# A change to a kernel

A Trainium2 kernel in raw Bass. Each change is traced through the code before it is run; then its result is given, and at the end why.

## The inputs

From the reference program:

~~~python
D_MODEL = 1024
BATCH = 1
SEQ = 256
DEPTH = 1
DILATED_PATTERNS = ((128, 1), (512, 4), (2048, 16))
N_GROUPS = len(DILATED_PATTERNS)
HEADS_PER_GROUP = 4
N_HEADS_A = N_GROUPS * HEADS_PER_GROUP
HEAD_DIM = 128
QKV_WIDTH = N_HEADS_A * HEAD_DIM
ATTN_OUT = HEADS_PER_GROUP * HEAD_DIM
CONV_DIM = D_MODEL
CONV_WIDTH = 31
D_FF = 2816
FFN_CONV_WIDTH = 3
N_BUCKETS = 32
MAX_DISTANCE = 2048
IN_WIDTH = 3 * QKV_WIDTH + 2 * CONV_DIM + 2 * D_MODEL
RMS_EPS = 1e-6
LN_EPS = 1e-5
NEG_INF = -1e30
CHUNK = 64
Q_BLOCK = 128
D_A = D_MODEL // 2
N_A = 64
H_A = D_A // N_A
LORA_W = max(32, int(round(1.8 * D_A ** 0.5 / 32)) * 32)
LORA_A = max(32, int(round(1.8 * D_A ** 0.5 / 32)) * 32)
LORA_G = max(32, int(round(0.6 * D_A ** 0.8 / 32)) * 32)
LNX_EPS = 64e-5
D_B = D_MODEL // 2
HD_B = 64
H_B = D_B // HD_B
D_FF_2 = ((8 * D_MODEL // 3 + 255) // 256) * 256
SHIFT_COLS = 3 * D_A + LORA_W + LORA_A + LORA_G
FOX_COLS = 3 * D_B + H_B
_drawn_inputs = setup_inputs
def setup_inputs(seed=0):
    out = dict(first_inputs(seed))
    for name, value in second_inputs(seed + 1).items():
        if name != "x":
            out[name + "_2"] = value
    return out
def setup_inputs(seed=0):
    import zlib
    import numpy as np
    out = dict(_drawn_inputs(seed))
    spreads = {}
    factors = {'b_gate': 7.942,
     'conv_ln_b': 3.286,
     'ffn_conv_b': 3.199,
     'ffn1_norm_2': 4.361,
     'mix_norm_2': 3.067,
     'rwkv_w_up_2': 8.0,
     'rwkv_a0_2': 8.0,
     'rwkv_k_k_2': 53.776,
     'rwkv_k_a_2': 6.026,
     'rwkv_lnx_g_2': 33.593,
     'rwkv_lnx_b_2': 64.0,
     'fox_f_bias_2': 2.793,
     'fox_q_norm_2': 8.0,
     'fox_k_norm_2': 8.0,
     'ffn2_norm_2': 4.808}
    for name, (base, spread) in spreads.items():
        noise = np.random.default_rng([zlib.crc32(name.encode()), seed]).standard_normal(out[name].shape)
        drawn = base * np.exp(spread * noise) if base else spread * noise
        out[name] = __import__('jax').numpy.asarray(drawn.astype(out[name].dtype))
    for name, factor in factors.items():
        out[name] = (out[name] * factor).astype(out[name].dtype)
    return out
~~~

## The kernel

This version passes the check below. Parts that the changes do not touch are left out, as marked.

~~~python
import math
from contextlib import ExitStack
import numpy as np
import concourse.bass as bass
from concourse import mybir
F32 = mybir.dt.float32
F32R = mybir.dt.float32r
ALU = mybir.AluOpType
ACT = mybir.ActivationFunctionType
AX = mybir.AxisListType
P = 128
T = 256
TT = T // P
D = 1024
NT = D // P
# ... lines 16 to 27 left out
FPAIRS = FT // 2
# ... lines 29 to 39 left out
RING = 3
# ... lines 41 to 62 left out
    def value(self, name):
        return self.count.get(name, 0)
    def one(self, name):
        self.count[name] = self.count.get(name, 0) + 1
        return 1
def block_pair(nc, inp, out, scratch, shifted):
    ctx = ExitStack()
    with ctx:
        S = Signals(nc, ctx)
        def sb(name, shape, dt=F32):
            return ctx.enter_context(nc.sbuf_tensor(name, shape, dt))
        bank = [ctx.enter_context(nc.psum_tensor(f"bank{b}", [P, 512], F32)) for b in range(8)]
# ... lines 75 to 77 left out
        X_hi, X_lo = sb("X_hi", [P, NT, T], F32R), sb("X_lo", [P, NT, T], F32R)
        Y_hi, Y_lo = sb("Y_hi", [P, NT, T], F32R), sb("Y_lo", [P, NT, T], F32R)
        x = sb("x", [P, NT, T])
        sq = sb("sq", [P, 4, 512])
        ident, ones, head_ones = sb("ident", [P, P]), sb("ones", [P, P]), sb("head_ones", [P, P])
        par = sb("par", [P, 5 * P])
        eps = sb("eps", [P, 4])
        rcol, rstd, diag = sb("rcol", [P, 4]), sb("rstd", [P, T]), sb("diag", [P, TT, P])
        ARENA = 18700
        arena = sb("arena", [P, ARENA])
        def region(at, *shape):
            n = int(np.prod(shape))
            assert at + n <= ARENA
            v = arena[:, at:at + n]
            if len(shape) == 2:
                v = v.rearrange("p (a b) -> p a b", a=shape[0])
            if len(shape) == 3:
                v = v.rearrange("p (a b c) -> p a b c", a=shape[0], b=shape[1])
            return v
        def flat(v):
            return v.rearrange("p a b -> p (a b)")
        def pairs(b):
            return bank[b][:, :].rearrange("p (m t) -> p m t", m=2)
        def over(v, n):
            return v[:, None, :].to_broadcast([P, n, v.shape[1]])
        rows, staged = {}, []
        def stage(name, group, row, ap, lo=0):
            rows[name] = group * P + row
            staged.append((group, row, lo, ap))
        at = 0
# ... lines 108 to 114 left out
        at = 0
# ... lines 116 to 128 left out
        at = 2 * P
        for name in ("ffn_conv_w", "conv_dw_w"):
            v = inp[name].rearrange("a k (r c) -> (a k r) c", c=P)
            first, done = at, 0
            while done < v.shape[0]:
                n = min(P - at % P, v.shape[0] - done)
                stage(name, at // P, at % P, v[done:done + n, :])
                at, done = at + n, done + n
            rows[name] = first
        assert at <= 5 * P
        def col(name, t=0, lo=0, hi=P):
            return par[lo:hi, rows[name] + t:rows[name] + t + 1]
# ... lines 141 to 170 left out
        A_END = len(chunks)
        def feed_forward(gate, val, down):
            b0 = len(chunks)
# ... lines 174 to 198 left out
        ffn_at = {}
# ... lines 200 to 202 left out
        B0 = len(chunks)
# ... lines 204 to 222 left out
        ffn_at[2] = feed_forward(lambda i: gate_source(2, i), lambda i: val_source(2, i),
                                 lambda i: down_source(2, i))
        TOTAL = len(chunks)
        LAYER_ENDS = (A_END, ffn_at[1], B0, ffn_at[2], TOTAL)
# ... lines 227 to 231 left out
        v_t = region(6144, TT, QKV)
        c_pad = region(9216, NT, PAD + T)
        s_t = region(9216, 2, 768)
        pT = region(9216 + 1536, 768)
        conv = region(11520, NT, T)
        gate_a = region(13568, NT, T)
        bias_t = region(15616, GROUPS * HPG, T)
        gate_c = sq[:, :, :].rearrange("p q (m t) -> p (q m) t", m=2)
        mixed_a = region(3072, NT, T)
# ... lines 241 to 243 left out
        x_in = region(0, TT, D)
        par_in = region(2048, 5, P)
        u_t = region(0, 2, 2 * T)
        acc = region(1024, 2, 2, T)
        act_t, f_t = region(2048, 2 * T), region(2560, 2 * T)
# ... lines 249 to 255 stand in the diff
        r_s, k_s, v_s = region(6144, HT, T), region(7168, HT, T), region(8192, HT, T)
        kk, rate = region(9216, HT, T), region(10240, HT, T)
# ... lines 258 to 271 left out
        fv = region(8192, TT, HALF)
# ... lines 273 to 281 left out
        bank_of, reads, times = {}, {}, [0] * 3
# ... lines 283 to 336 left out
        def ar_part(k):
            return ar.rearrange("p (c t) (k s) -> p t c k s", c=NCH, k=2)[:, :, :, k, :]
# ... lines 339 to 350 stand in the diff
            def all_to_tokens(src, b):
                for c in range(NCH):
# ... lines 353 to 357 left out
            def head_sums(src):
                for tt in range(TT):
# ... lines 360 to 364 left out
            def turn_factors(src, b):
                for t in range(HT):
                    for tt in range(TT):
                        mm = pe.transpose(bank[b + t // 2][:, t % 2 * T + tt * P:t % 2 * T + (tt + 1) * P],
                                          src[:, 2 * tt + t // 2, t % 2 * P:(t % 2 + 1) * P], ident[:])
# ... lines 370 to 377 stand in the diff
                mm = pe.matmul(bank[6 + t // 2][:, t % 2 * T:t % 2 * T + T], lora_w[0:32, 0, t * P:(t + 1) * P],
                               lora_act[0:32, 0, :], start=True, stop=True)
# ... lines 380 to 384 left out
            columns(B0 + 2)
            columns(B0 + 3)
            pe.wait_ge(S["kk_squared"], 1)
            pe.wait_ge(S["rstd"], state["rstd"])
# ... lines 389 to 579 left out
        def act_mixer(told, act, a, split, square, root, spread, state):
# ... lines 581 to 594 left out
            for ready, b, dst, gain, name in (("decay_in", 6, dec, "rwkv_w0_2", "decay_read"),
                                              ("rate_in", 4, rate, "rwkv_a0_2", "rate_read")):
                act.wait_ge(S[ready], 1)
                for t in range(HT):
                    done = name or "act_step"
                    a.activation(dst[:, t, :], bank[b + t // 2][:, t % 2 * T:t % 2 * T + T], ACT.Sigmoid,
                                 bias=col(gain, t)).then_inc(S[done], told.one(done))
# ... lines 602 to 606 left out
            a.activation(head_col, bank[3][:, 256:272], ACT.Sqrt, bias=eps[:, 3:4], scale=1.0).then_inc(
# ... lines 608 to 617 left out
            a.activation(z, z, ACT.Ln, bias=ones[32:32 + NH, 0:1], scale=1.0).then_inc(
                S["forget_log"], told.one("forget_log"))
            split(B0 + 7)
            act.wait_ge(S["sums"], 1)
            a.activation(flat(dec_prev), flat(dec_prev), ACT.Exp).then_inc(S["decays"], told.one("decays"))
            a.activation(flat(dec), flat(dec_inv), ACT.Exp).then_inc(S["decays"], told.one("decays"))
            a.activation(flat(dec_inv), flat(dec_inv), ACT.Exp, scale=-1.0).then_inc(S["decays"], told.one("decays"))
# ... lines 625 to 630 left out
            for n in range(1, LEVELS + 1):
# ... lines 632 to 637 left out
                if n >= 4:
                    m = B_FOX + n
                    act.wait_ge(S["chunk_used"], m + 1)
# ... lines 641 to 643 left out
                    v[1].then_inc(S[f"bank{bank_of[m]}_read"], 1)
# ... lines 645 to 653 left out
            for k, (src, e) in enumerate(((fq, 0), (fk, 0), (y_t, 2))):
# ... lines 655 to 657 left out
                if k == 0:
                    for m in range(B_FOX, B_FOX + 4):
                        act.wait_ge(S[f"bank{bank_of[m]}_read"], reads[m])
                a.activation(flat(late_sq), flat(src), ACT.Square).then_inc(S["late_squared"], told.one("late_squared"))
                act.wait_ge(S["head_sums"], k + 2)
                a.activation(head_col, bank[3][:, 256:272], ACT.Sqrt, bias=eps[:, e:e + 1], scale=1.0 / HD).then_inc(
                    S["head_root"], told.one("head_root"))
                split(B_GA + k + 2)
            for it in range(FUNITS + 1):
# ... lines 667 to 680 left out
                if it == 2:
                    act.wait_ge(S["y_ready"], 1)
                    a.activation(Y_hi[:, 0:HT, :], y_t, ACT.Copy).then_inc(S["y_hi"], told.one("y_hi"))
                if it:
                    t, i = divmod(it - 1, TT)
                    act.wait_ge(S["f_pv_done"], it)
                    a.activation(Y_hi[:, HT + t, i * P:(i + 1) * P], bank[7][:, 0:P], ACT.Copy).then_inc(
                        S["f_out_hi"], told.one("f_out_hi"))
            for n in range(B_FP, ffn_at[2]):
                split(n + 2)
                if n == B_FP:
                    for g, lo in ((gate_2a, 0), (gate_2b, 4)):
                        for m in range(B_GA + lo, B_GA + lo + 4):
                            act.wait_ge(S[f"bank{bank_of[m]}_read"], reads[m])
                        a.activation(flat(g), flat(g), ACT.Sigmoid).then_inc(S["gate_2"], told.one("gate_2"))
                for p in ((0, 1) if n == B_WO - 1 else (2, 3) if n == B_WO else ()):
                    act.wait_ge(S["mixed"], 4 + p + 1)
                    a.activation(X_hi[:, 2 * p:2 * p + 2, :], gate_2a[:, 2 * p:2 * p + 2, :], ACT.Copy).then_inc(
                        S["mixed_hi"], told.one("mixed_hi"))
        def dve_mixer(told, dve, v, split, diagonals, out_bank, state):
# ... lines 701 to 704 left out
            v.tensor_scalar(q_gain, col("fox_q_norm_2"), HD ** -0.5, None, ALU.mult).then_inc(
# ... lines 706 to 740 left out
            v.tensor_scalar(nabs, z, -1.0, None, ALU.mult).then_inc(S["dve_step"], told.one("dve_step"))
# ... lines 742 to 746 left out
            for t in range(HT):
                v.tensor_scalar(kk[:, t, :], k_s[:, t, :], col("rwkv_k_k_2", t), None, ALU.mult).then_inc(
# ... lines 749 to 759 left out
            dve.wait_ge(S["sums"], told.value("sums"))
# ... lines 761 to 776 left out
            v.tensor_scalar(z, z, 0.0, None, ALU.min).then_inc(S["dve_step"], told.one("dve_step"))
            dve.wait_ge(S["dve_step"], told.value("dve_step"))
            v.tensor_tensor(nabs, nabs, z, ALU.subtract).then_inc(S["dve_step"], told.one("dve_step"))
# ... lines 780 to 786 left out
                v.tensor_tensor(o, o, bank[4 + f][:, :], ALU.mult).then_inc(S["dve_step"], told.one("dve_step"))
# ... lines 788 to 793 left out
            v.tensor_tensor(flat(k_s), flat(k_s), flat(early), ALU.mult).then_inc(S["dve_step"], told.one("dve_step"))
            dve.wait_ge(S["dve_step"], told.value("dve_step"))
            v.tensor_tensor(flat(rate), flat(rate), flat(kk), ALU.mult).then_inc(S["dve_step"], told.one("dve_step"))
# ... lines 797 to 842 left out
            v.tensor_tensor(xt_inv, m_b[:, :, 0:CHUNK], over(levels[:, 0, :], NCH * HT), ALU.mult).then_inc(
                S["dve_step"], told.one("dve_step"))
            dve.wait_ge(S["dve_step"], told.value("dve_step"))
            v.tensor_tensor(xt_inv, xt_inv, over(eye[:], NCH * HT), ALU.add).then_inc(
                S["xt_first"], told.one("xt_first"))
            dve.wait_ge(S["xt_first"], told.value("xt_first"))
            for n in range(1, LEVELS + 1):
                for f in range(2):
                    v.tensor_tensor(half_n[:, f, :].rearrange("p (u s) -> p u s", u=8),
                                    m_b[:, 8 * f:8 * f + 8, 0:CHUNK], over(levels[:, n, :], 8), ALU.mult).then_inc(
# ... lines 853 to 870 left out
                    v.tensor_tensor(state_t, state_t, src, ALU.add).then_inc(S["dve_step"], told.one("dve_step"))
# ... lines 872 to 902 left out
            for it in range(FUNITS + 1):
# ... lines 904 to 932 left out
                if it == 1:
                    for t in range(HT):
                        v.tensor_scalar(y_t[:, t, :], y_t[:, t, :], col("rwkv_lnx_g_2", t),
                                        col("rwkv_lnx_b_2", t), ALU.mult, ALU.add).then_inc(
# ... lines 937 to 944 left out
                if it == 3:
                    dve.wait_ge(S["y_hi"], 1)
                    v.tensor_tensor(Y_lo[:, 0:HT, :], y_t, Y_hi[:, 0:HT, :].bitcast(F32), ALU.subtract).then_inc(
                        S["y_lo"], told.one("y_lo"))
                    dve.wait_ge(S["y_lo"], told.value("y_lo"))
                if it:
                    t, i = divmod(it - 1, TT)
                    dve.wait_ge(S["f_out_hi"], it)
                    v.tensor_tensor(Y_lo[:, HT + t, i * P:(i + 1) * P], bank[7][:, 0:P],
                                    Y_hi[:, HT + t, i * P:(i + 1) * P].bitcast(F32), ALU.subtract).then_inc(
                        S["f_out_lo"], told.one("f_out_lo"))
                    dve.wait_ge(S["f_out_lo"], told.value("f_out_lo"))
            for n in range(B_FP, ffn_at[2]):
                split(n + 2)
                if n == B_FP:
                    dve.wait_ge(S["gate_2"], 1)
                    dve.wait_ge(S["chunk_used"], B_FP)
                    for p in range(4):
                        o = gate_2a[:, 2 * p:2 * p + 2, :]
                        v.tensor_tensor(o, o, pairs(p), ALU.mult).then_inc(S["dve_step"], told.one("dve_step"))
                        dve.wait_ge(S["dve_step"], told.value("dve_step"))
                ps = (0, 1) if n == B_WO - 1 else (2, 3) if n == B_WO else ()
                for p in ps:
                    dve.wait_ge(S["gate_2"], 2)
                    dve.wait_ge(S["chunk_used"], B_WO)
                    ga, gb = gate_2a[:, 2 * p:2 * p + 2, :], gate_2b[:, 2 * p:2 * p + 2, :]
                    v.tensor_tensor(gb, gb, pairs(4 + p), ALU.mult).then_inc(S["dve_step"], told.one("dve_step"))
# ... lines 972 to 980 left out
        def _(sp):
            told = Count()
            def load(n, slot, parts):
                if n >= RING:
                    sp.wait_ge(S["w_lo"], n - 2)
                for src, c0 in parts:
                    k, c = src.shape[1], src.shape[2]
                    dst = raw[slot][:, :].rearrange("p (k c) -> p k c", k=k)[:, :, c0:c0 + c]
                    sp.dma_start(dst, src).then_inc(S[f"w_landed{slot}"], 16)
# ... lines 990 to 997 left out
            sp.wait_ge(S["out_stored"], 16 * 2 * TT)
# ... lines 999 to 1006 left out
        def _(pool):
# ... lines 1008 to 1023 left out
            g.memset(ones[:], 1.0).then_inc(S["pool_step"], told.one("pool_step"))
# ... lines 1025 to 1056 left out
        def _(act):
# ... lines 1058 to 1060 left out
            def split(n):
                if n >= TOTAL:
                    return
                slot = n % RING
                act.wait_ge(S[f"w_landed{slot}"], landed[n])
                if n > 2:
                    act.wait_ge(S["chunk_used"], n - 2)
                a.activation(w_hi[slot][:, :], raw[slot][:, :], ACT.Copy).then_inc(S["w_hi"], told.one("w_hi"))
            def square(p, source):
                if 4 * state["norm"] + p - 3 > 0:
                    act.wait_ge(S["sq_used"], 4 * state["norm"] + p - 3)
                a.activation(sq[:, p, :], source, ACT.Square).then_inc(S["sq_ready"], told.one("sq_ready"))
            def root(e):
                a.activation(small[:, 61:62], ones[:, 0:1], ACT.Sqrt)
                act.wait_ge(S["sq_used"], 4 * state["norm"] + 4)
                a.activation(rcol[:, 2:4], bank[3][:, 256:258], ACT.Sqrt, bias=eps[:, e:e + 1],
                             scale=1.0 / D).then_inc(S["column"], told.one("column"))
                act.wait_ge(S["column"], told.value("column"))
                state["norm"] += 1
            def spread():
                state["spread"] += 1
                act.wait_ge(S["spread"], state["spread"])
                a.activation(rstd[:], bank[3][:, 0:T], ACT.Copy).then_inc(S["rstd"], told.one("rstd"))
                act.wait_ge(S["rstd"], told.value("rstd"))
            def x_scaled(gain, ahead):
                for p in range(4):
                    act.wait_ge(S["x_updated"], 4 * state["upd"] + p + 1)
# ... lines 1088 to 1093 stand in the diff
                split(ahead)
                spread()
            def post_norm(last):
                for p in range(4):
                    if p < 3:
                        act.wait_ge(S["pair_summed"], 3 * LAYER_ENDS.index(last) + p + 1)
                    else:
# ... lines 1101 to 1107 stand in the diff
                act.dma_start(par_in[row:row + n, group, lo:lo + c], ap).then_inc(S["par_landed"], 16)
            act.dma_start(heads[0:BUCKETS, 0:GROUPS * HPG], inp["rel_bias"]).then_inc(S["rel_landed"], 16)
            split(0)
# ... lines 1111 to 1113 left out
            x_scaled("norm_mix_pre", 2)
            def feed(k):
                b0, before = ffn_at[k], FPAIRS * state["ffn"]
                state["ffn"] += 1
                def taps(side, i, done):
                    for m in range(2):
                        a.activation(acc[:, side, m, :], u_t[:, side, m * T:m * T + T], ACT.Identity,
                                     bias=tap_bias(side, i, m), scale=tap(side, i, m, 2)).then_inc(
# ... lines 1122 to 1135 left out
                def f_part(i):
                    act.wait_ge(S["f_ready"], before + i + 1)
                    if i >= 2:
                        act.wait_ge(S["chunk_used"], b0 + 3 * i - 1)
                    a.activation(flat(Y_hi[:, 2 * (i % 2):2 * (i % 2) + 2, :]), f_t, ACT.Copy).then_inc(
# ... lines 1141 to 1159 left out
            for n in range(A_GA):
                if n:
                    split(n + 2)
                if n < A_QKV and n % 2 == 1:
                    act.wait_ge(S[f"bank{bank_of[n]}_read"], reads[n])
# ... lines 1165 to 1167 left out
                if n >= A_QKV + 12:
                    j = n - A_QKV - 12
                    act.wait_ge(S["chunk_used"], n + 1)
# ... lines 1171 to 1174 left out
            for it in range(UNITS + 1):
# ... lines 1176 to 1193 left out
                if it == 1:
                    act.wait_ge(S["mean_summed"], 1)
                    a.activation(rcol[:, 2:4], bank[3][:, 256:258], ACT.Copy, scale=1.0 / D).then_inc(
                        S["column"], told.one("column"))
                    act.wait_ge(S["column"], told.value("column"))
# ... lines 1199 to 1204 left out
                if it:
                    j, i = divmod(it - 1, TT)
                    act.wait_ge(S["pv_done"], it)
                    a.activation(Y_hi[:, j, i * P:(i + 1) * P], bank[3][:, 384:512], ACT.Copy).then_inc(
                        S["attn_hi"], told.one("attn_hi"))
            for n in range(A_AO, A_END):
                split(n + 2)
                if n == A_AO:
                    for t in range(2 * NT):
                        g, name = (gate_a, "gate_a") if t < NT else (gate_c, "gate_c")
                        act.wait_ge(S[f"bank{bank_of[A_GA + t // 2]}_read"], reads[A_GA + t // 2])
                        a.activation(g[:, t % NT, :], g[:, t % NT, :], ACT.Sigmoid,
                                     bias=col("b_gate", t)).then_inc(S[name], told.one(name))
                    act.wait_ge(S["normed"], 1)
                    for r in PW_ROWS:
                        for t in (2 * r, 2 * r + 1):
                            a.activation(conv[:, t, :], conv[:, t, :], ACT.Silu, bias=col("conv_ln_b", t),
                                         scale=col("conv_ln_g", t)).then_inc(S["silu"], told.one("silu"))
                    act.wait_ge(S["silu"], told.value("silu"))
                if n in (A_AO, A_AO + 1):
                    for r in PW_ROWS[:2] if n == A_AO else PW_ROWS[2:]:
                        if n > A_AO:
                            act.wait_ge(S["chunk_used"], A_PW)
                        a.activation(Y_hi[:, 2 * r:2 * r + 2, :], conv[:, 2 * r:2 * r + 2, :], ACT.Copy).then_inc(
                            S["silu_hi"], told.one("silu_hi"))
                if n >= A_WO - 1 and n < A_WO + 1:
                    for p in (0, 1) if n < A_WO else (2, 3):
                        act.wait_ge(S["mixed"], p + 1)
                        a.activation(X_hi[:, 2 * p:2 * p + 2, :], mixed_a[:, 2 * p:2 * p + 2, :], ACT.Copy).then_inc(
                            S["mixed_hi"], told.one("mixed_hi"))
            post_norm(A_END)
            x_scaled("norm_ffn_pre", ffn_at[0] + 2)
            feed(0)
            post_norm(ffn_at[1])
            x_scaled("ffn1_norm_2", ffn_at[1] + 2)
            feed(1)
            x_scaled("mix_norm_2", B0 + 2)
            act_mixer(told, act, a, split, square, root, spread, state)
            x_scaled("ffn2_norm_2", ffn_at[2] + 2)
            feed(2)
            for p in range(4):
                act.wait_ge(S["x_updated"], 4 * state["upd"] + p + 1)
                for t in (2 * p, 2 * p + 1):
                    a.activation(xg[:, t, :], x[:, t, :], ACT.Copy, scale=col("final_norm_2", t)).then_inc(
                        S["xf_ready"], told.one("xf_ready"))
                square(p, flat(x[:, 2 * p:2 * p + 2, :]))
            root(0)
        @block.vector
# ... lines 1253 to 1259 stand in the diff
                slot = n % RING
                dve.wait_ge(S["w_hi"], n + 1)
                v.tensor_tensor(w_lo[slot][:, :], raw[slot][:, :], w_hi[slot][:, :].bitcast(F32),
                                ALU.subtract).then_inc(S["w_lo"], told.one("w_lo"))
            def diagonals(invert=True):
                state["column"] += 1
                dve.wait_ge(S["column"], state["column"])
# ... lines 1267 to 1271 left out
                v.tensor_scalar(diag[:, 0, :], ident[:], rcol[:, c:c + 1], None, ALU.mult).then_inc(
                    S["dve_step"], told.one("dve_step"))
# ... lines 1274 to 1308 stand in the diff
                    else:
                        dve.wait_ge(S["chunk_used"], last)
                    xp = flat(x[:, 2 * p:2 * p + 2, :])
# ... lines 1312 to 1317 stand in the diff
                def convolve(side, i, done, ready):
                    dve.wait_ge(S[ready], i * 2 + 2)
# ... lines 1320 to 1327 left out
                def evacuate(side, i, name):
                    chunk = b0 + side if i == 0 else b0 + 3 * i - 1 + side
                    dve.wait_ge(S["chunk_used"], chunk + 1)
                    dve.wait_ge(S["rstd"], state["rstd"])
                    v.tensor_tensor(u_t[:, side].rearrange("p (m t) -> p m t", m=2), pairs(2 * (i % 2) + side),
                                    over(rstd[:], 2), ALU.mult).then_inc(S[name], told.one(name))
# ... lines 1334 to 1382 left out
            for b in range(4):
                dve.wait_ge(S["x_turned"], b + 1)
                v.tensor_copy(flat(x[:, 2 * b:2 * b + 2, :]), bank[4 + b][:, :]).then_inc(
                    S["x_updated"], told.one("x_updated"))
                dve.wait_ge(S["x_updated"], told.value("x_updated"))
# ... lines 1388 to 1396 left out
            dve.wait_ge(S["table_ready"], told.value("table_ready"))
            r = DILATION[2]
# ... lines 1399 to 1405 stand in the diff
                    t, k = taps_left.pop(0)
                    src, w = c_pad[:, t, k:k + T], col("conv_dw_w", k * NT + t)
                    if k == 0:
                        v.tensor_scalar(conv[:, t, :], src, w, col("conv_dw_b", t), ALU.mult, ALU.add).then_inc(
# ... lines 1410 to 1434 left out
            for it in range(UNITS + 1):
# ... lines 1436 to 1469 left out
                if it == 2:
                    dve.wait_ge(S["spread"], 2)
                    v.tensor_tensor(conv, conv, over(bank[3][:, 0:T], NT), ALU.subtract).then_inc(
# ... lines 1473 to 1476 left out
                if it == 4:
                    dve.wait_ge(S["spread"], 3)
                    v.tensor_tensor(conv, conv, over(bank[3][:, 0:T], NT), ALU.mult).then_inc(
                        S["normed"], told.one("normed"))
                    dve.wait_ge(S["normed"], told.value("normed"))
                if it:
                    j, i = divmod(it - 1, TT)
                    dve.wait_ge(S["attn_hi"], it)
                    v.tensor_tensor(Y_lo[:, j, i * P:(i + 1) * P], bank[3][:, 384:512],
                                    Y_hi[:, j, i * P:(i + 1) * P].bitcast(F32), ALU.subtract).then_inc(
                        S["attn_lo"], told.one("attn_lo"))
                    dve.wait_ge(S["attn_lo"], told.value("attn_lo"))
            for n in range(A_AO, A_END):
                split(n + 2)
                if n in (A_AO, A_AO + 1):
                    for k in (0, 1) if n == A_AO else (2, 3):
                        r = PW_ROWS[k]
                        dve.wait_ge(S["silu_hi"], k + 1)
                        v.tensor_tensor(Y_lo[:, 2 * r:2 * r + 2, :], conv[:, 2 * r:2 * r + 2, :],
                                        Y_hi[:, 2 * r:2 * r + 2, :].bitcast(F32), ALU.subtract).then_inc(
                            S["silu_lo"], told.one("silu_lo"))
                if n == A_PW:
                    dve.wait_ge(S["gate_a"], NT)
                    dve.wait_ge(S["chunk_used"], A_PW)
                    for p in range(4):
                        v.tensor_tensor(mixed_a[:, 2 * p:2 * p + 2, :], gate_a[:, 2 * p:2 * p + 2, :],
                                        pairs(4 + p), ALU.mult).then_inc(S["attn_gated"], told.one("attn_gated"))
                    dve.wait_ge(S["attn_gated"], told.value("attn_gated"))
                    dve.wait_ge(S["gate_c"], NT)
                if n >= A_WO - 1 and n < A_WO + 1:
                    dve.wait_ge(S["chunk_used"], A_WO)
                    ps = (0, 1) if n < A_WO else (2, 3)
                    for p in ps:
                        gc, mp = gate_c[:, 2 * p:2 * p + 2, :], mixed_a[:, 2 * p:2 * p + 2, :]
                        v.tensor_tensor(gc, gc, pairs(p), ALU.mult).then_inc(S["dve_step"], told.one("dve_step"))
                        dve.wait_ge(S["dve_step"], told.value("dve_step"))
                        v.tensor_tensor(mp, mp, gc, ALU.add).then_inc(S["mixed"], told.one("mixed"))
                    for p in ps:
                        mp = mixed_a[:, 2 * p:2 * p + 2, :]
# ... lines 1516 to 1532 stand in the diff
            dve.wait_ge(S["column"], state["column"])
            v.reciprocal(rcol[:, 0:2], rcol[:, 2:4]).then_inc(S["rcol"], told.one("rcol"))
            dve.wait_ge(S["rcol"], told.value("rcol"))
            for t in range(TT):
# ... lines 1537 to 1541 left out
        def _(pe):
            told = Count()
            state = {"norm": 0, "xg": 0, "diagonals": 0, "rstd": 0, "ffn": 0}
            def split_ready(n):
                pe.wait_ge(S["w_lo"], n + 1)
            def three(o, w, x3, start=False, stop=False):
                (wh, wl), (xh, xl) = w, x3
# ... lines 1549 to 1560 stand in the diff
                                   (hi[:, k, :], lo[:, k, :]), start=k == 0 and m == 0, stop=k == NT - 1)
                mm.then_inc(S["chunk_used"], told.one("chunk_used"))
                if fresh:
                    state["xg"] += 1
            def by_tokens(n, slot, b):
                split_ready(n)
                for k in range(NT):
                    wh, wl = (w[slot][:, k * 256:k * 256 + 256] for w in (w_hi, w_lo))
                    for t in range(TT):
                        xh, xl = (h[:, k, t * P:(t + 1) * P] for h in (X_hi, X_lo))
# ... lines 1571 to 1577 stand in the diff
                    steps = [(k, 2 * p + m) for p in range(4) for k in range(2) for m in range(2)]
                for at, (k, o) in enumerate(steps):
                    c = k * D + o * P
                    mm = three(bank[first_bank + o // 2][:, o % 2 * T:o % 2 * T + T],
                               (w_hi[slot][:, c:c + P], w_lo[slot][:, c:c + P]), (hi[:, k0 + k, :], lo[:, k0 + k, :]),
# ... lines 1583 to 1601 stand in the diff
                pe.wait_ge(S["diagonals"], state["diagonals"])
                for t in range(TT):
                    mm = pe.matmul(bank[3][:, t * P:t * P + P], ones[:, :], diag[:, t, :], start=True, stop=True)
                mm.then_inc(S["spread"], told.one("spread"))
            def feed(k):
                b0, before = ffn_at[k], FPAIRS * state["ffn"]
# ... lines 1608 to 1615 stand in the diff
                    by_columns(at + 2, (b0 + 2) % RING, 2 * (1 - parity))
                    if first and i == 0:
                        pe.wait_ge(S["rstd"], state["rstd"])
                    else:
                        pe.wait_ge(S["val_read"], i + before)
                    by_columns(at + 3, b0 % RING, 2 * (1 - parity) + 1)
                    pe.wait_ge(S["f_lo"], i + (before + 1))
                    by_rows(at + 4, (b0 + 1) % RING, 4, Y_hi, Y_lo, 2 * parity, first and i == 0, False)
                body(0, b0, 0, first=True)
                body(1, b0 + 3, 1, first=True)
                with pe.Fori(1, (FPAIRS - 1) // 2) as h:
# ... lines 1627 to 1636 stand in the diff
                for m in range(2):
                    for t in range(TT):
                        mm = pe.transpose(bank[4 + b][:, m * T + t * P:m * T + t * P + P],
# ... lines 1640 to 1652 left out
            for n in range(A_GA):
                b = bank_of[n]
                if reads[n] - 1 > 0:
                    pe.wait_ge(S[f"bank{b}_read"], reads[n] - 1)
# ... lines 1657 to 1669 stand in the diff
                    if it == 0:
                        pe.wait_ge(S["tap_done"], 6 * CONV_W)
                        for b, r in enumerate(all_read(A_GA)):
# ... lines 1673 to 1681 left out
                    pe.wait_ge(S[f"bank{bank_of[n]}_read"], reads[n] - 1)
                    by_columns(n, n % RING, bank_of[n])
                if it == 1:
                    pe.wait_ge(S["tap_done"], NT * CONV_W)
# ... lines 1686 to 1697 left out
                if it == 1:
                    for t in range(NT):
                        for tt in range(TT):
                            mm = pe.matmul(bank[3][:, 256 + tt:257 + tt], conv[:, t, tt * P:(tt + 1) * P],
                                           ones[:, 0:1], start=t == 0 and tt == 0, stop=t == NT - 1,
                                           skip_group_check=True)
# ... lines 1704 to 1725 left out
            for n in range(A_AO, A_END):
                if n < A_PW:
                    pe.wait_ge(S["attn_lo"], UNITS)
                    r = n - A_AO
                    by_rows(n, n % RING, 4, Y_hi, Y_lo, 2 * r, r == 0, r == 1)
                elif n < A_WO:
# ... lines 1732 to 1734 left out
                    pe.wait_ge(S["silu_lo"], k + 1)
                    by_rows(n, n % RING, 0, Y_hi, Y_lo, 2 * PW_ROWS[k], k == 0, k == 3)
# ... lines 1737 to 1743 stand in the diff
            feed(1)
            pe_mixer(told, pe, state, by_columns, by_tokens, by_rows, sum_squares, spread)
            feed(2)
            sum_squares()
            pe.wait_ge(S["xf_ready"], NT)
            for t in range(TT):
                for h in range(2):
                    for f in range(4):
                        mm = pe.transpose(bank[4 + 2 * t + h][:, f * P:(f + 1) * P],
                                          xg[:, 4 * h + f, t * P:(t + 1) * P], ident[:])
# ... lines 1754 to 1773 left out
~~~

## The check

Each version is built for the chip and then run in the instruction-level simulator with its race detector on. The run must end, and the outputs must be finite and agree with the reference within bounds. A version can fail by a data race, a semaphore race, a deadlock, NaN or inf, wrong values, a read of memory that it has not written, or a refusal by the build. The simulator fills memory that was never written with NaN and refuses most reads of bytes that still belong to an earlier tile.

## Change 1, to the kernel above

~~~diff
--- before.py
+++ after.py
@@ -249,7 +249,7 @@
         xg = region(4096, NT, T)
         out_t = region(6144, TT, D)
         glu = region(3072, 2, 2, 2 * T)
-        tmp = region(6144, 2 * T)
+        gained = region(6144, 4, 2 * T)
         ar = region(0, NCH * HT, 2 * CHUNK)
         bonus, g_out = region(2048, HT, T), region(3072, HT, T)
         b_dec, k_dec = region(4096, HT, T), region(5120, HT, T)
@@ -339,12 +339,12 @@
         def head(v, h, *rest):
             return v[(slice(HD * h, HD * (h + 1)), *rest)]
         def pe_mixer(told, pe, state, by_columns, by_tokens, by_rows, sum_squares, spread):
-            def columns(n, fresh=False, tokens=False):
+            def columns(n, fresh=False, tokens=False, midway=None):
                 pe.wait_ge(S[f"bank{bank_of[n]}_read"], reads[n] - 1)
                 if tokens:
                     by_tokens(n, n % RING, bank_of[n])
                 else:
-                    by_columns(n, n % RING, bank_of[n], fresh=fresh)
+                    by_columns(n, n % RING, bank_of[n], fresh=fresh, midway=midway)
             def to_tokens(src, c, t, h, o):
                 return pe.matmul(o, head(src, h, t, slice(c * CHUNK, (c + 1) * CHUNK)),
                                  head(ident, h, slice(HD * h, HD * (h + 1))), start=True, stop=True)
@@ -370,8 +370,7 @@
                 mm.then_inc(S["factors_turned"], told.one("factors_turned"))
             columns(B0, fresh=True)
             sum_squares()
-            spread()
-            columns(B0 + 1)
+            columns(B0 + 1, midway=spread)
             pe.wait_ge(S["lora_landed"], 64)
             pe.wait_ge(S["lora_act"], 3)
             for t in range(HT):
@@ -1088,6 +1087,7 @@
                     for t in (2 * p, 2 * p + 1):
                         a.activation(X_hi[:, t, :], x[:, t, :], ACT.Copy, scale=col(gain, t)).then_inc(
                             S["xg_hi"], told.one("xg_hi"))
+                for p in range(4):
                     square(p, flat(x[:, 2 * p:2 * p + 2, :]))
                 state["upd"] += 1
                 root(0)
@@ -1101,7 +1101,7 @@
                         act.wait_ge(S["chunk_used"], last)
                     square(p, bank[4 + p][:, :])
                 root(0)
-                spread()
+                state["spread"] += 1
             act.wait_ge(S["par_cleared"], 1)
             for group, row, lo, ap in staged:
                 n, c = ap.shape
@@ -1253,7 +1253,7 @@
         def _(dve):
             told = Count()
             v = nc.vector
-            state = {"column": 0, "rstd": 0, "xg": 0, "ffn": 0}
+            state = {"column": 0, "rstd": 0, "spread": 0, "xg": 0, "ffn": 0}
             def split(n):
                 if n >= TOTAL:
                     return
@@ -1274,35 +1274,50 @@
                 v.tensor_scalar(diag[:, 1, :], ident[:], rcol[:, c + 1:c + 2], None, ALU.mult).then_inc(
                     S["diagonals"], told.one("diagonals"))
                 dve.wait_ge(S["diagonals"], told.value("diagonals"))
-            def x_low(gain):
-                for t in range(NT):
+            def x_low_pair(p, gain):
+                for t in (2 * p, 2 * p + 1):
                     dve.wait_ge(S["xg_hi"], state["xg"] * NT + t + 1)
                     v.scalar_tensor_tensor(out=X_lo[:, t, :], in0=x[:, t, :], scalar=col(gain, t),
                                            in1=X_hi[:, t, :].bitcast(F32), op0=ALU.mult,
                                            op1=ALU.subtract).then_inc(S["xg_lo"], told.one("xg_lo"))
+            def x_norm():
                 state["xg"] += 1
                 diagonals()
                 state["rstd"] += 1
+                state["spread"] += 1
             def out_bank(n, dst, other=None):
                 b = bank_of[n]
                 dve.wait_ge(S["chunk_used"], n + 1)
                 dve.wait_ge(S["rstd"], state["rstd"])
                 v.tensor_tensor(dst, pairs(b), over(rstd[:], 2), ALU.mult).then_inc(S[f"bank{b}_read"], 1)
                 dve.wait_ge(S[f"bank{b}_read"], reads[n])
-            def post_norm(gain):
+            def post_norm(gain, last, next_gain):
+                for p in range(4):
+                    if p < 3:
+                        dve.wait_ge(S["pair_summed"], 3 * LAYER_ENDS.index(last) + p + 1)
+                    else:
+                        dve.wait_ge(S["chunk_used"], last)
+                    for m in range(2):
+                        v.tensor_scalar(gained[:, p, m * T:m * T + T], bank[4 + p][:, m * T:m * T + T],
+                                        col(gain, 2 * p + m), None, ALU.mult).then_inc(
+                            S["dve_step"], told.one("dve_step"))
                 diagonals()
-                state["rstd"] += 1
-                dve.wait_ge(S["rstd"], state["rstd"])
+                state["spread"] += 1
+                dve.wait_ge(S["spread"], state["spread"])
                 for p in range(4):
-                    for m in range(2):
-                        v.scalar_tensor_tensor(out=tmp[:, m * T:m * T + T], in0=bank[4 + p][:, m * T:m * T + T],
-                                               scalar=col(gain, 2 * p + m), in1=rstd[:], op0=ALU.mult,
-                                               op1=ALU.mult).then_inc(S["dve_step"], told.one("dve_step"))
-                        dve.wait_ge(S["dve_step"], told.value("dve_step"))
+                    v.tensor_tensor(pairs(4 + p), gained[:, p, :].rearrange("p (m t) -> p m t", m=2),
+                                    over(bank[3][:, 0:T], 2), ALU.mult).then_inc(
+                        S["dve_step"], told.one("dve_step"))
+                    dve.wait_ge(S["dve_step"], told.value("dve_step"))
                     xp = flat(x[:, 2 * p:2 * p + 2, :])
-                    v.tensor_tensor(xp, xp, tmp[:], ALU.add).then_inc(S["x_updated"], told.one("x_updated"))
+                    v.tensor_tensor(xp, xp, bank[4 + p][:, :], ALU.add).then_inc(
+                        S["x_updated"], told.one("x_updated"))
                     dve.wait_ge(S["x_updated"], told.value("x_updated"))
-            def residual(last, scale, first_bank=4):
+                    if p:
+                        x_low_pair(p - 1, next_gain)
+                x_low_pair(3, next_gain)
+                x_norm()
+            def residual(last, scale, next_gain=None, first_bank=4):
                 for p in range(4):
                     if p < 3:
                         dve.wait_ge(S["pair_summed"], 3 * LAYER_ENDS.index(last) + p + 1)
@@ -1312,6 +1327,11 @@
                     v.scalar_tensor_tensor(out=xp, in0=bank[first_bank + p][:, :], scalar=scale, in1=xp,
                                            op0=ALU.mult, op1=ALU.add).then_inc(S["x_updated"], told.one("x_updated"))
                     dve.wait_ge(S["x_updated"], told.value("x_updated"))
+                    if p and next_gain:
+                        x_low_pair(p - 1, next_gain)
+                if next_gain:
+                    x_low_pair(3, next_gain)
+                    x_norm()
             def feed(k):
                 b0, before = ffn_at[k], FPAIRS * state["ffn"]
                 state["ffn"] += 1
@@ -1399,7 +1419,9 @@
             v.tensor_copy(table[0:HPG, 2, r - 1:T:r], bank[3][0:HPG, r - 1:T:r]).then_inc(
                 S["table_ready"], told.one("table_ready"))
             dve.wait_ge(S["table_ready"], told.value("table_ready"))
-            x_low("norm_mix_pre")
+            for p in range(4):
+                x_low_pair(p, "norm_mix_pre")
+            x_norm()
             taps_left = [(2 * p + m, k) for p in range(NT // 2) for k in range(CONV_W) for m in range(2)]
             def convolve(count):
                 for _ in range(min(count, len(taps_left))):
@@ -1516,17 +1538,14 @@
                         dve.wait_ge(S["mixed_hi"], p + 1)
                         v.tensor_tensor(X_lo[:, 2 * p:2 * p + 2, :], mp, X_hi[:, 2 * p:2 * p + 2, :].bitcast(F32),
                                         ALU.subtract).then_inc(S["mixed_lo"], told.one("mixed_lo"))
-            post_norm("norm_mix_post")
-            x_low("norm_ffn_pre")
+            state["spread"] += 2
+            post_norm("norm_mix_post", A_END, "norm_ffn_pre")
             feed(0)
-            post_norm("norm_ffn_post")
-            x_low("ffn1_norm_2")
+            post_norm("norm_ffn_post", ffn_at[1], "ffn1_norm_2")
             feed(1)
-            residual(B0, 0.5)
-            x_low("mix_norm_2")
+            residual(B0, 0.5, "mix_norm_2")
             dve_mixer(told, dve, v, split, diagonals, out_bank, state)
-            residual(ffn_at[2], 1.0, first_bank=0)
-            x_low("ffn2_norm_2")
+            residual(ffn_at[2], 1.0, "ffn2_norm_2", first_bank=0)
             feed(2)
             residual(TOTAL, 0.5)
             state["column"] += 1
@@ -1549,12 +1568,14 @@
                 pe.matmul(o, wh, xh, start=start, stop=False, skip_group_check=True)
                 pe.matmul(o, wh, xl, start=False, stop=False, skip_group_check=True)
                 return pe.matmul(o, wl, xh, start=False, stop=stop, skip_group_check=True)
-            def by_columns(n, slot, b, source=None, fresh=False):
+            def by_columns(n, slot, b, source=None, fresh=False, midway=None):
                 split_ready(n)
                 hi, lo = source or (X_hi, X_lo)
                 for k in range(NT):
                     if fresh:
                         pe.wait_ge(S["xg_lo"], state["xg"] * NT + k + 1)
+                    if midway and k == 3:
+                        midway()
                     for m in range(2):
                         c = k * 256 + m * P
                         mm = three(bank[b][:, m * T:m * T + T], (w_hi[slot][:, c:c + P], w_lo[slot][:, c:c + P]),
@@ -1571,7 +1592,7 @@
                         mm = three(bank[b][:, t * T:t * T + T], (xh, xl), (wh, wl), start=k == 0 and t == 0,
                                    stop=k == NT - 1)
                 mm.then_inc(S["chunk_used"], told.one("chunk_used"))
-            def by_rows(n, slot, first_bank, hi, lo, k0, first, last, final=False):
+            def by_rows(n, slot, first_bank, hi, lo, k0, first, last, final=False, sums=False):
                 split_ready(n)
                 steps = [(k, o) for k in range(2) for o in range(NT)]
                 if final:
@@ -1583,19 +1604,26 @@
                                start=first and k == 0 and o % 2 == 0, stop=last and k == 1)
                     if final and at in (3, 7, 11):
                         mm.then_inc(S["pair_summed"], 1)
+                    if sums and at in (8, 12):
+                        sum_pair(at // 4 - 2)
                 mm.then_inc(S["chunk_used"], told.one("chunk_used"))
+                if sums:
+                    sum_pair(2)
+                    sum_pair(3)
+            def sum_pair(p):
+                if p == 0 and state["rstd"] > 0:
+                    pe.wait_ge(S["rstd"], state["rstd"])
+                pe.wait_ge(S["sq_ready"], 4 * state["norm"] + p + 1)
+                for m in range(2):
+                    for t in range(TT):
+                        mm = pe.matmul(bank[3][:, 256 + t:257 + t], sq[:, p, m * T + t * P:m * T + t * P + P],
+                                       ones[:, 0:1], start=p == 0 and m == 0 and t == 0,
+                                       stop=p == 3 and m == 1, skip_group_check=True)
+                mm.then_inc(S["sq_used"], told.one("sq_used"))
+                state["norm"] += p == 3
             def sum_squares():
-                if state["rstd"] > 0:
-                    pe.wait_ge(S["rstd"], state["rstd"])
                 for p in range(4):
-                    pe.wait_ge(S["sq_ready"], 4 * state["norm"] + p + 1)
-                    for m in range(2):
-                        for t in range(TT):
-                            mm = pe.matmul(bank[3][:, 256 + t:257 + t], sq[:, p, m * T + t * P:m * T + t * P + P],
-                                           ones[:, 0:1], start=p == 0 and m == 0 and t == 0,
-                                           stop=p == 3 and m == 1, skip_group_check=True)
-                    mm.then_inc(S["sq_used"], told.one("sq_used"))
-                state["norm"] += 1
+                    sum_pair(p)
             def spread(copied=True):
                 state["diagonals"] += 1
                 state["rstd"] += copied
@@ -1608,8 +1636,7 @@
                 state["ffn"] += 1
                 by_columns(b0, b0 % RING, 0, fresh=True)
                 sum_squares()
-                spread()
-                by_columns(b0 + 1, (b0 + 1) % RING, 1)
+                by_columns(b0 + 1, (b0 + 1) % RING, 1, midway=spread)
                 def body(i, at, parity, first=False):
                     if not first or i == 1:
                         pe.wait_ge(S["gate_read"], i + before)
@@ -1627,10 +1654,9 @@
                     for parity in range(2):
                         body(h * 2 + parity, h * 6 + (b0 + 3 * parity), parity)
                 pe.wait_ge(S["f_lo"], before + FPAIRS)
-                by_rows(b0 + 32, (b0 + 32) % RING, 4, Y_hi, Y_lo, 0, False, True, final=True)
+                by_rows(b0 + 32, (b0 + 32) % RING, 4, Y_hi, Y_lo, 0, False, True, final=True, sums=k == 0)
             def post_norm():
-                sum_squares()
-                spread()
+                spread(False)
             pe.wait_ge(S["ident_ready"], 1)
             pe.wait_ge(S["x_landed"], 16)
             for b in range(4):
@@ -1657,13 +1683,12 @@
                 if n == 2:
                     pe.wait_ge(S["table_ready"], GROUPS)
                 if n < A_QKV + 12:
-                    by_columns(n, n % RING, b, fresh=n == 0)
+                    by_columns(n, n % RING, b, fresh=n == 0, midway=spread if n == 1 else None)
                 else:
                     by_tokens(n, n % RING, b)
                 if n == 0:
                     pe.wait_ge(S["table_ready"], GROUPS)
                     sum_squares()
-                    spread()
             for it in range(UNITS + 1):
                 if it < UNITS:
                     j, i = divmod(it, TT)
@@ -1737,7 +1762,7 @@
                 else:
                     r = n - A_WO
                     pe.wait_ge(S["mixed_lo"], r + 1)
-                    by_rows(n, n % RING, 4, X_hi, X_lo, 2 * r, r == 0, r == 3, final=r == 3)
+                    by_rows(n, n % RING, 4, X_hi, X_lo, 2 * r, r == 0, r == 3, final=r == 3, sums=r == 3)
             post_norm()
             feed(0)
             post_norm()
~~~

### Trace

1. The hunks, in order.
 - `tmp = region(6144, 2 * T)` becomes `gained = region(6144, 4, 2 * T)`, arena words 6144 to 8192.
 - `columns` and `by_columns` take `midway`, called at k == 3. In the mixer, `feed` and layer A (n == 1), `spread` moves inside the second chunk.
 - ACT `x_scaled` makes all eight X_hi tiles before the four squares. ACT `post_norm` drops `spread()` (a wait, the rstd copy, a wait) for a counter step.
 - DVE gains `state["spread"]`; `x_low` splits into `x_low_pair` and `x_norm`.
 - DVE `post_norm` fills `gained` early, reads bank 3 columns 0 to 256 directly, writes banks 4 to 7 and adds them to x.
 - `residual` interleaves `x_low_pair`.
 - PE `by_rows` gains `sums`; `sum_pair` writes bank 3 columns 256 and 257. PE `post_norm` is `spread(False)`.

2. Space for `gained`. `ARENA` is 18700, so 8192 fits. `v_t` covers 6144 to 9216. Could PE still be reading it? The final chunk waits `mixed_lo`, which follows attention on DVE, and PE matmuls complete in program order. `mixed_a` and `glu` end at 5120. `r_s` and `k_s` begin at 6144 and 7168, but belong to the later mixer. The shown regions are clear; lines 258 to 271 are left out.

3. First DVE access in `post_norm`. For p = 0 it waits `pair_summed` at 3*index + 1, raised at step 3 of the final `by_rows`, when bank 4 is finished. PE then writes bank 5. p = 3 waits `chunk_used` >= last. Every bank is complete before its gain is applied.

4. ACT squares bank 4+p under the same wait while DVE reads it. Is that a collision? Both accesses are reads, so no bytes can differ and no data race over values exists. The Trainium skill on PSUM says that two engines reading one bank and quadrant at once do collide on silicon. The check runs in a simulator with a race detector, and nothing printed shows it rejecting unordered reads. This stays the one open risk.

5. Is `gained` read before it lands? Its eight writes raise `dve_step`, with no immediate wait. `diagonals()` follows and ends with `dve.wait_ge(S["diagonals"], told.value("diagonals"))`, attached to a later DVE instruction. The Trainium skill calls the DVE queue strict FIFO, and a wait on a later instruction's completion lies between. The printed `diag[:, 0, :]` write likewise relies on the later increment. Then `spread` is waited for. The reads are covered.

6. DVE overwrites bank 4+p through `pairs(4 + p)`. Has ACT finished reading it? ACT's square raises `sq_ready`, PE's `sum_pair` raises `sq_used`, ACT's `root` waits for it and raises `column`, and DVE waits for `column`. That chain covers all four banks. The write is fp32 with one PSUM input (bank 3), and the add to x has one PSUM input, so both are legal. `dve_step` is waited for between them. The shapes of the write are [P, 2, 256] throughout.

7. Spread counts by hand. Layer A's x norm is 1; the convolution norm's two waits are 2 and 3; `post_norm` is 4; the FFN x norm is 5; the second `post_norm` is 6. DVE: `x_norm` gives 1, `+= 2` gives 3, `post_norm` waits for 4, its `x_norm` makes 5, the next waits for 6. ACT's step in `post_norm` keeps its next wait at 5; its attention steps are left out, but are unchanged. No early wait appears.

8. rstd counts. ACT now copies only in `x_scaled`; DVE increments only in `x_norm`; PE only for `copied=True`. After layer A's first norm all three stand at 1, and at 2 in `feed(0)`. Consistent.

9. With the rstd copy gone, who protects bank 3 after `spread(False)`? PE next runs `by_columns(b0, fresh=True)` into bank 0, waiting on `xg_lo` up to k = 7. Tile 7 is produced by `x_low_pair(3)`, after all four bank 3 reads and their waits. Only then does `sum_squares` write bank 3. Reuse of `diag` by the following `x_norm` comes after DVE's own `spread` wait, so PE has read the old one.

10. `sum_pair` inside `by_rows`. At step 8 PE waits for `sq_ready` of pair 0; ACT needs `pair_summed` from step 3. Step 12 needs pair 1 from step 7, and the other two come after step 15. ACT's last printed split in layer A, `split(A_END + 1)`, waits for `chunk_used` A_END - 1, met before the final chunk. No cycle. For feed(0), the final i = 10 uses banks 0 and 1, and bank 3's last value (i = 9) is consumed before `f_lo` reaches FPAIRS. In layer A, `mixed_lo` 4 follows DVE's reads of `pairs(3)`. Sums start with `start` only at p = 0, in a different bank from the open groups.

11. `midway` at k == 3. PE waits for `diagonals`, which needs `column`, which needs `sq_used` from the `sum_squares` just run. DVE's `x_norm` waits on nothing from the second chunk. ACT's `split(ahead)` stands before its `spread()` wait, so weights are not blocked behind it. The group in bank 1 is open while bank 3 is written with `start=True`; the Trainium skill's zero region on PSUM is one bank, so the partial sum stays. `body(0)` still waits for rstd before filling bank 3. For `bank_of[1]` and `bank_of[B0 + 1]` the lines are left out.

12. X_lo written early in `residual` and `post_norm`. For pair 0, could the final chunk still read X_lo? Layer A's final chunk reads tiles 6 and 7 (k0 = 2*3); pair 3 is written only after `chunk_used` >= last. The feed finals read Y. The mixer's final rows are left out; ACT's X_hi writes there rest on the same `x_updated` order.

13. ACT/DVE deadlock in the interleave. DVE after p = 1 waits for X_hi of tiles 0 and 1; ACT makes these after `x_updated` 1, already raised. At the end pair 3 needs `x_updated` 4, also raised. ACT's squares come afterwards and need only earlier `sq_used`. `gate_c` shares sq, but its reads precede `mixed`, hence `pair_summed`. Nothing circular.

14. Weighing. No certain fault was met. The riskiest new access is DVE's overwrite of banks 4 to 7 after ACT's squares, closed by DVE's wait on `column`. The concurrent reads of step 4 leave a residual chance of a bank conflict. The forecast is that the version passes.

Verdict before the run: it passes the check (chance of passing: 80 in 100).

### Result

The version failed with a data race.

~~~text
PsumBankConflict: PSUM bank conflict (core 0): DVE READ(bank4) and the earlier Activation READ(bank4) both use PSUM bank 4, partitions 0-31, and nothing orders them: the earlier instruction is Activation instruction #177 and engine DVE is only synchronized with Activation instructions through #176.
Prior Instruction I-928 : ACT Activation wait:S[sq_used]>=5 out=[dt.float32@sq_set:[[2048, 128], [1, 512]]] in=[dt.float32@bank4_set:[[512, 128], [1, 512]], 0, 1, 0] func=ActivationFunctionType.Square  update:S[sq_ready]++1
Current Instruction I-2833 : DVE TensorScalarPtr wait:S[pair_summed]>=1 out=[dt.float32@arena_set+6144:[[18700, 128], [1, 256]]] in=[dt.float32@bank4_set:[[512, 128], [1, 256]], dt.float32@par_set+8:[[640, 128], [1, 1]]] op0=AluOpType.mult reverse0=False op1=AluOpType.bypass reverse1=False apply_transpose=False is_tensor_scalar_addr=False is_scalar_tensor_tensor=False is_tensor_tensor_scan=False negate_second_output=False  update:S[dve_step]++1
~~~

## Trying a fix

Step 4 found this: DVE I-2833, reading bank4 after `pair_summed` >= 1, is unordered against ACT's Square I-928. That square's `sq_used` >= 5 gives norm 2; the second `post_norm` has norm 4. DVE must wait for `sq_ready` before each gain, covering banks 4 to 7.

~~~diff
--- before.py
+++ after.py
@@ -1298,4 +1298,5 @@
                     else:
                         dve.wait_ge(S["chunk_used"], last)
+                    dve.wait_ge(S["sq_ready"], 8 * LAYER_ENDS.index(last) + 9 + p)
                     for m in range(2):
                         v.tensor_scalar(gained[:, p, m * T:m * T + T], bank[4 + p][:, m * T:m * T + T],
~~~

The counts are 9 to 12 and 17 to 20, the squares of norms 2 and 4, so each DVE gain follows ACT's read of its bank. ACT's squares wait on PE and need no later DVE step, so no cycle appears. The second count assumes that the left-out lines of `feed` hold no square. A conflict hidden behind this one, perhaps on bank 3 or in a left-out region over `gained`, is the remaining risk. Chance of passing: 82 in 100.

The patched version passed the check.

The run confirms that each gain, ordered after ACT's square of the same bank, passes; the patched version was not run on a chip. The patch cures the fault. It gives up the overlap of a square with the gain of its own bank and leaves the early gains otherwise in place. The `pair_summed` and `chunk_used` waits are now implied by `sq_ready`. The counts 17 to 20 rest on left-out lines of `feed`, as the forecast says.

## Why change 1 failed

The deciding rule stands in the message and in the Trainium skill on PSUM: two engines on one bank and quadrant need an order, reads against reads included.

The old `post_norm` began with `diagonals()`, whose wait on `column` follows `root`, hence `sq_used`, hence every square. That protected the old bank reads.

A chip would be exposed: the skill measured `PSUM_COLLISION` and mostly wrong data for ScalarE reads against VectorE reads. This kernel was not run there.

The trace in hindsight. Step 4 went wrong. It found the exact pair, then wrote "Both accesses are reads, so no bytes can differ and no data race over values exists" and "nothing printed shows it rejecting unordered reads". The first contradicts the skill page the step itself cites, which reports colliding reads returning wrong data. The second is true of the printed check, but it is no ground for a pass: two waits for the same `pair_summed` count do not order the engines that wait. Step 14 then reduced it to a "residual chance". Its "No certain fault was met" and its forecast of a pass were wrong, and so was its choice of the overwrite as the riskiest new access: the fault was in the early reads.

Step 3 checked the DVE wait only against PE's writes, not against the other reader. Step 6 is sound for the overwrite, but its `column` wait comes after the `gained` reads of the banks.

Step 8 said "DVE increments only in `x_norm`"; that holds for the printed lines only, as `dve_mixer` is partly left out. No other step named a second fault, and the run of the patched version showed none.

To carry over. When a change makes an engine read a PSUM bank that another engine also reads in the same quadrant, look for a chain of waits that orders the two readers. A shared wait on the producer does not order them, and both being reads does not excuse the overlap.
